# A change to a kernel

A Trainium2 kernel in raw Bass. Each change is traced through the code before it is run; then its result is given, and at the end why.

## The inputs

From the reference program:

~~~python
D_MODEL = 1024
BATCH = 1
SEQ = 512
DEPTH = 2
HEAD_DIM = 64
NSA_HEADS = 8
NSA_KV_HEADS = 2
NSA_GROUP = NSA_HEADS // NSA_KV_HEADS
SB_HEADS = 8
CMP_BLOCK = 32
CMP_STRIDE = 16
SLC_BLOCK = 64
SLC_TOPK = 16
WINDOW = 512
WIN_QBLOCK = 128
SLC_QCHUNK = 64
SB_QBLOCK = 128
D_FF = 2816
CONV_WIDTH = 3
ROPE_THETA = 10000.0
RMS_EPS = 1e-6
NEG_INF = -1e30
FORCE_BONUS = 1e4
NSA_WIDTH = NSA_HEADS * HEAD_DIM
KV_WIDTH = NSA_KV_HEADS * HEAD_DIM
SB_WIDTH = SB_HEADS * HEAD_DIM
IN_SPLITS = (NSA_WIDTH, 6 * KV_WIDTH, 3 * NSA_HEADS, 3 * SB_WIDTH, 2 * D_MODEL)
IN_WIDTH = sum(IN_SPLITS)
DEPTH_2 = 1
NA_HEADS = 8
NA_WIDTH = NA_HEADS * HEAD_DIM
NA_ROWS = 8
NA_COLS = 16
GRID_W = 64
DIL_PAIRS = ((128, 1), (512, 4), (2048, 16))
NB_GROUPS = len(DIL_PAIRS)
NB_HEADS_PER_GROUP = 4
NB_HEADS = NB_GROUPS * NB_HEADS_PER_GROUP
NB_WIDTH = NB_HEADS * HEAD_DIM
ALIBI_MAX_EXP = 8.0
LOCAL_QBLOCK = 64
N_IN = 3 * NA_WIDTH + 3 * NB_WIDTH + 2 * D_MODEL
NORM_EPS = 1e-6
def setup_inputs(seed=0):
    out = dict(first_inputs(seed))
    for name, value in second_inputs(seed + 1).items():
        if name != "x":
            out[name + "_2"] = value
    return out
def setup_inputs(seed=0):
    import zlib
    import numpy as np
    out = dict(_drawn_inputs(seed))
    spreads = {}
    factors = {'ck_pe': 28.492,
     'ck_b1': 48.519,
     'cv_pe': 4.859,
     'cv_b1': 7.888,
     'conv_b': 4.051,
     'g_post_ffn': 3.237,
     'ffn1_pre_g_2': 3.345,
     'ffn1_post_g_2': 4.931,
     'na_rpb_2': 2.773,
     'mix_post_g_2': 2.782,
     'ffn2_pre_g_2': 3.945,
     'ffn2_post_g_2': 5.8}
    for name, (base, spread) in spreads.items():
        noise = np.random.default_rng([zlib.crc32(name.encode()), seed]).standard_normal(out[name].shape)
        drawn = base * np.exp(spread * noise) if base else spread * noise
        out[name] = jnp.asarray(drawn.astype(out[name].dtype))
    for name, factor in factors.items():
        out[name] = (out[name] * factor).astype(out[name].dtype)
    return out
~~~

## The kernel

This version passes the check below. Parts that the changes do not touch are left out, as marked.

~~~python
import concourse.bass as bass
from concourse import mybir
from contextlib import ExitStack
import numpy as np
P = 128
T = 512
D = 1024
KT = D // P
TT = T // P
HD = 64
FF = 2816
FT = FF // P
# ... lines 13 to 52 left out
        to, (at, n) = (c, CONST_COLS[name]) if name in CONST_COLS else (c2, CONST2_COLS[name])
# ... lines 54 to 83 left out
def build(nc, A, consts, consts2, toep, out):
# ... lines 85 to 89 left out
    with ctx:
        def sem(name):
            return ctx.enter_context(nc.semaphore(name))
        def keep(name, shape, dt=f32):
            return ctx.enter_context(nc.sbuf_tensor(name, shape, dt))
# ... lines 95 to 100 left out
        negones = keep("negones", [P, P])
# ... lines 102 to 115 left out
        ident = C("ident")
        class Region:
            def __enter__(self):
                self.stack = ExitStack()
                self.stack.__enter__()
                return self
            def get(self, name, shape, dt=f32):
                return self.stack.enter_context(nc.sbuf_tensor(name, shape, dt))
            def __exit__(self, *a):
                self.stack.__exit__(*a)
        with Region() as r:
            branch = r.get("branch", [P, KT, T])
        hh = keep("hh", [P, KT, T], f32r)
        hl = keep("hl", [P, KT, T], f32r)
        with Region() as r:
            cosT = r.get("cosT", [P, T])
            sinT = r.get("sinT", [P, T])
            convc = r.get("convc", [P, CONVN])
            peT = r.get("peT", [P, DEPTH * 2, CMPL])
            cb1 = r.get("cb1", [P, DEPTH])
            with Region() as q:
                a1hi = q.get("a1hi", [P, FT, T], f32r)
                a1lo = q.get("a1lo", [P, FT, T], f32r)
            with Region() as q:
                posi = q.get("posi", [P, T], i32)
                ang = q.get("ang", [P, T])
                trn = q.get("trn", [P, T])
                trr = q.get("trr", [P, T])
                crows = q.get("crows", [88, 4, P])
                perows = q.get("perows", [CMPL, DEPTH * 2, P])
                xin = q.get("xin", [P, TT, D])
                grows = q.get("grows", [GAINS * KT, P])
            with Region() as q:
                onhi = q.get("onhi", [P, 4, T], f32r)
                onlo = q.get("onlo", [P, 4, T], f32r)
                with Region() as n:
                    nqT = n.get("nqT", [P, 4, T])
                    kT = n.get("kT", [P, 4, T])
                    kcT = n.get("kcT", [P, 2, NCMP])
                    vc = n.get("vc", [NCMP, 2, HD])
                    nv = n.get("nv", [P, TT, 4 * HD])
                    gate = n.get("gate", [P, TT, 24])
                    cs = n.get("cs", [P, 32, NCMP])
                    cstat = n.get("cstat", [P, 3, 32])
                    nstat = n.get("nstat", [P, 3, 64])
                    with Region() as m:
                        kvA = m.get("kvA", [P, 2, T])
                        kvB = m.get("kvB", [P, 2, T])
                        w1 = m.get("w1", [P, 2, CMPL, HD])
                        w2 = m.get("w2", [P, HD])
                        hid = m.get("hid", [P, 2 * NCMP])
                    with Region() as m:
                        nP = m.get("nP", [P, 3, 2, T])
                        nPT = m.get("nPT", [P, 2, 2, T])
                        sv = m.get("sv", [P, TT, 8 * HD])
                        skT = m.get("skT", [P, 4, T])
                        sqT = m.get("sqT", [P, 4, T])
                oshi = q.get("oshi", [P, 4, T], f32r)
# ... lines 174 to 180 stand in the diff
                    ylo = n.get("ylo", [P, KT, T], f32r)
                    ga = n.get("ga", [P, T])
                    gb = n.get("gb", [P, T])
        with Region() as r:
            with Region() as q:
                a2hi = q.get("a2hi", [P, FT, T], f32r)
                a2lo = q.get("a2lo", [P, FT, T], f32r)
            with Region() as q:
                cst2 = q.get("cst2", [P, CONST2_N])
                tab = q.get("tab", [P, 8, 8, BAND])
                with Region() as n:
                    bqT = n.get("bqT", [P, 3, 2, T])
                    bkT = n.get("bkT", [P, 3, 2, T])
                    with Region() as m:
                        bv0 = m.get("bv0", [P, 7, 4 * HD])
                        bv = m.get("bv", [P, 2, TT, 4 * HD])
                obhi = q.get("obhi", [P, 6, T], f32r)
                oblo = q.get("oblo", [P, 6, T], f32r)
                with Region() as n:
                    aqT = n.get("aqT", [P, 4, T])
                    akT = n.get("akT", [P, 4, T])
                oahi = q.get("oahi", [P, 4, T], f32r)
                oalo = q.get("oalo", [P, 4, T], f32r)
                with Region() as n:
                    ob = n.get("ob", [P, 6, T])
                with Region() as n:
                    av = n.get("av", [P, 7, 8 * HD])
                    with Region() as m:
                        bstat = m.get("bstat", [P, 3, 48])
                        lse = m.get("lse", [P, 48])
                        with Region() as k:
                            dtab0 = k.get("dtab0", [P, 4, 3 * P])
                            dtab = k.get("dtab", [P, 8, P])
                            bP = k.get("bP", [P, 3, 2, WIN])
                            bPT = k.get("bPT", [P, 2, 2, WIN])
                        with Region() as k:
                            lseT = k.get("lseT", [4, 3, T])
                            alp = k.get("alp", [4, 3, T])
                            mz = k.get("mz", [4, 2, T])
                    with Region() as m:
                        avT = m.get("avT", [P, 4, T])
                        namask_bf = m.get("namask_bf", [P, 3, 32], bf16)
                        aP = m.get("aP", [P, 3, 2, WIN])
                        aPT = m.get("aPT", [P, 2, 2, WIN])
                        astat = m.get("astat", [P, 3, 32])
                with Region() as n:
                    y2hi = n.get("y2hi", [P, KT, T], f32r)
                    y2lo = n.get("y2lo", [P, KT, T], f32r)
                    ga2 = n.get("ga2", [P, T])
                    gb2 = n.get("gb2", [P, T])
        with Region() as r:
            ostage = r.get("ostage", [P, TT, D])
        def C2(name):
            at, n = CONST2_COLS[name]
            return cst2[:, at:at + n]
        pair = [ctx.enter_context(nc.psum_tensor(f"pair{i}", [P, 2, 512], f32)) for i in range(4)]
        bank = [pair[i // 2][:, i % 2, :] for i in range(8)]
        RSTD = bank[4]
        SQUARES = bank[5]
        NORM = [bank[6], bank[7]]
        YSUM = bank[6]
        w_loaded = [sem("w_loaded0"), sem("w_loaded1")]
        hi_ready = sem("hi_ready")
        lo_ready = sem("lo_ready")
        tile_done = sem("tile_done")
        dve_read = sem("dve_read")
        SEMS = {}
        for name in """const_in const2_in start_in table_in pos_in gains_in zeros_set toep_zero toep_filled
            start_x gains_t gains_set tables_t tables_copied ang_ready sin_done tables_ready negones_set
            x_ready sq_done sq_used sum_done rstd_done h_set hh_ready h_ready
            rs_ready rope_done k_exchanged cmp_in kvAB_ready v_ready v_ready_dve gateT_set gate_t gate_ready
            cmp_hid cmp_act cmp_out cmp_ready cs_done cs_masked cs_exp cs_probs
            nsa_scores nsa_max nsa_exp nsa_scaled nsa_transposed nsa_copied nsa_pv nsa_ohi nsa_ofree
            sqk_act sqk_dve z_done l_done L_ready Ls_ready arg_done w_ready spv_done so_hi so_lo
            gates_set y_set y2_hi y_ready
            aff_done conv_done gelu_done act_mul act_hi_done act_ready
            aqk_act aqk_dve av_turned av_act av_dve tab_in namask_set na_scores na_biased na_exp na_scaled na_transposed na_copied na_pv na_ohi na_ofree
            bqk_act bqk_dve dtab_set dil_scores dil_biased dil_exp dil_scaled dil_transposed dil_copied dil_pv ob_copied ln_done lse_ready lseT_done lseT_ready mx_ready aexp_done
            alpha_ready alpha_b alpha_used ob_hi ob_ready out_t out_ca out_cd out_st""".split():
            SEMS[name] = sem(name)
        S = type("Named", (), SEMS)
        NSA = [step for t in range(4) for step in [(t, None, None)] + [(t, b, i) for b in range(2) for i in range(TT)]]
        NSA_SCORES = [k for k, step in enumerate(NSA) if step[1] is not None]
# ... lines 264 to 272 stand in the diff
        NA_UNITS = [(DEPTH * VL + u // 2, u % 2) for u in range(47, 53)]
        def dil_cols(k, g, t, tiles):
            by_head = bstat[:, k, 16 * g + 8 * t:16 * g + 8 * t + 8].rearrange("p (h i) -> p h i", i=TT)
            return by_head[:, :, tiles[0]:tiles[-1] + 1]
        block = ctx.enter_context(nc.Block())
        w_in, w_in2 = A["w_in"], A["w_in_2"]
        @block.sync
        def _(sp):
            def unit(v, s, parts):
                sp.wait_ge(lo_ready, 2 * v + s + 1)
                for dst, src in parts:
                    sp.dma_start(dst, src).then_inc(w_loaded[s], 16)
            def wide(W, c0, s):
                src = W.rearrange("(k p) c -> p k c", p=P)[:, :, bass.ds(c0, 256)]
                dst = raw[:, s, :].rearrange("p (k c) -> p k c", k=8)
                return [(dst[:, 0:4], src[:, 0:4]), (dst[:, 4:8], src[:, 4:8])]
            def twin(Wa, ca, Wb, cb, s):
                dst = raw[:, s, :].rearrange("p (k t c) -> p k t c", k=8, t=2)
                return [(dst[:, :, i], W.rearrange("(k p) c -> p k c", p=P)[:, :, bass.ds(c, P)])
                        for i, (W, c) in enumerate(((Wa, ca), (Wb, cb)))]
            def half_rows(W, m, half, s):
                src = W[half * FH * P:(half + 1) * FH * P, bass.ds(m * P, P)].rearrange("(k p) c -> p k c", p=P)
                dst = raw[:, s, 0:FH * P].rearrange("p (k c) -> p k c", k=FH)
                return [(dst[:, 0:6], src[:, 0:6]), (dst[:, 6:FH], src[:, 6:FH])]
            def gated(W, c0, Wp, kp, m, s):
                dst = raw[:, s, 0:(KT + kp) * P].rearrange("p (k c) -> p k c", k=KT + kp)
                return [(dst[:, 0:KT], W.rearrange("(k p) c -> p k c", p=P)[:, :, bass.ds(c0, P)]),
                        (dst[:, KT:KT + kp], Wp.rearrange("(k p) c -> p k c", p=P)[:, :, bass.ds(m * P, P)])]
            sp.dma_start(cst[:, :], consts).then_inc(S.const_in, 16)
            for i in range(TT):
                sp.dma_start(xin[:, i, :], A["x"][0, i * P:(i + 1) * P, :]).then_inc(S.start_in, 16)
            sp.dma_start(posi[:, :], A["positions"].broadcast_to([P, T])).then_inc(S.pos_in, 16)
            norms = [("g_pre_mix", 0), ("g_post_mix", 0), ("g_pre_ffn", 0), ("g_post_ffn", 0),
                     ("g_pre_mix", 1), ("g_post_mix", 1), ("g_pre_ffn", 1), ("g_post_ffn", 1),
                     ("ffn1_pre_g_2", 0), ("ffn1_post_g_2", 0), ("mix_pre_g_2", 0), ("mix_post_g_2", 0),
                     ("ffn2_pre_g_2", 0), ("ffn2_post_g_2", 0)]
            for n, (name, l) in enumerate(norms):
                sp.dma_start(grows[n * KT:(n + 1) * KT, :], A[name][l].rearrange("(k p) -> k p", p=P)).then_inc(S.gains_in, 16)
            with sp.Fori(0, DEPTH) as l:
                v0 = l * VL
                W = w_in[l]
                for i in range(2):
                    unit(v0, i, wide(W, 256 * i, i))
                unit(v0 + 1, 0, wide(W, 512, 0))
                unit(v0 + 1, 1, twin(W, 768, W, 1024, 1))
                unit(v0 + 2, 0, twin(W, 896, W, 1152, 0))
                sp.wait_ge(S.x_ready, KT * (2 * l + 1))
                sp.wait_ge(S.tables_ready, 1)
                for kv, name in enumerate(("ck", "cv")):
                    for d in range(2):
                        sp.dma_start(w1[d * HD:(d + 1) * HD, kv], A[name + "_w1"][l].rearrange("(p d) h -> d p h", d=HD)).then_inc(S.cmp_in, 16)
# ... lines 324 to 394 left out
        def _(act):
# ... lines 396 to 484 left out
            with act.Fori(0, DEPTH) as l:
# ... lines 486 to 533 left out
                act.wait_ge(S.cmp_out, l + 1)
                act.activation(kcT[:, 0], bank[4][:, 0:NCMP], ACT.Copy)
                for g in range(2):
                    act.activation(kcT[(1 - g) * HD:(2 - g) * HD, 1], bank[4][g * HD:(g + 1) * HD, 0:NCMP], ACT.Copy)
                act.activation(vc[:, :, :], bank[4][0:NCMP, 64:192].rearrange("p (a c) -> p a c", a=2), ACT.Copy).then_inc(S.cmp_ready, 1)
                sb_qk(1, 1)
                for s in range(2):
                    tile(v0 + 5, s, 0)
                    act.activation(sv[:, 0:2, s * 256:(s + 1) * 256], bank[2 * s][:, :].rearrange("p (i c) -> p i c", i=2), ACT.Copy).then_inc(S.sqk_act, 1)
                    upper(v0 + 6, s)
                    if s == 0:
                        act.wait_ge(S.cs_masked, l + 1)
                        act.activation(cs[:, :, :], cs[:, :, :], ACT.Exp).then_inc(S.cs_exp, 1)
                def nsa_exp(a):
                    i = NSA[NSA_SCORES[a]][2]
                    w = (i + 1) * P
                    act.wait_ge(S.nsa_max, NA_ * l + a + 1)
                    if a >= 3:
                        act.wait_ge(S.nsa_transposed, NK * l + NSA_SCORES[a - 3] + 1)
                    for hf in range(2):
                        o = act.activation(nP[:, a % 3, hf, 0:w], pair[a % 2][:, hf, 0:w], ACT.Exp,
                                           bias=nstat[:, 0, 2 * a + hf:2 * a + hf + 1], accum_out=nstat[:, 1, 2 * a + hf:2 * a + hf + 1])
                    o.then_inc(S.nsa_exp, 1)
                def nsa_copy(k):
                    w = (NSA[k][2] + 1) * P
                    act.wait_ge(S.nsa_transposed, NK * l + k + 1)
                    if k >= 2:
                        act.wait_ge(S.nsa_pv, NK * l + k - 1)
                    act.activation(nPT[:, k % 2, :, 0:w], pair[2][:, :, 0:w], ACT.Copy).then_inc(S.nsa_copied, 1)
                def nsa_upper(t):
                    act.wait_ge(S.nsa_pv, NK * l + 9 * t + 9)
                    act.activation(onhi[:, t], bank[6 + t % 2][:, :], ACT.Copy).then_inc(S.nsa_ohi, 1)
                nsa_exp(0)
                for k in range(NK):
                    if k in NSA_AT:
                        if NSA_AT[k] + 1 < NA_:
                            nsa_exp(NSA_AT[k] + 1)
                        nsa_copy(k)
                    if k % 9 == 2 and k > 9:
                        nsa_upper(k // 9 - 1)
                nsa_upper(3)
                act.preload_act_table_set("natural_log_exp_and_others")
                def sb_softplus(n):
                    w = sb_step(n)[2]
                    e = sE[n % 2][:, :, 0:w]
                    act.wait_ge(S.z_done, SBN * l + n + 1)
                    if n >= 2:
                        act.wait_ge(S.L_ready, SBN * l + n - 1)
                    act.activation(e, pair[n % 3][:, :, 0:w], ACT.Abs)
                    act.drain()
                    act.activation(e, e, ACT.Exp, scale=-1.0)
# ... lines 585 to 591 stand in the diff
                    if n + 1 < SBN:
                        sb_softplus(n + 1)
                    w = sb_step(n)[2]
                    act.wait_ge(S.arg_done, SBN * l + n + 1)
# ... lines 596 to 603 stand in the diff
                out_proj(v0 + 14, 0, 4 * l + 1)
                pre_norm(4 * l + 2, 2 * l + 1)
                with act.Fori(0, FH) as i:
                    for s in range(2):
                        v = v0 + 16 + i
                        f = 2 * i + s
                        for mt, dst in ((0, tg), (1, tu)):
                            tile(v, s, mt)
                            if mt == 1:
                                upper(v + 1, s)
                            act.wait_ge(S.act_ready, FT * l + f + 1)
                            at = 176 * l + f + FT * mt
                            act.activation(dst[:, 0], bank[2 * s + mt][:, :], ACT.Identity,
                                           bias=convc[:, bass.ds(at + 132, 1)], scale=convc[:, bass.ds(at + 88, 1)]).then_inc(S.aff_done, 1)
                        act.wait_ge(S.conv_done, 2 * FT * l + 2 * f + 1)
                        act.activation(tg[:, 1], tg[:, 0], ACT.Gelu_apprx_tanh).then_inc(S.gelu_done, 1)
                        act.wait_ge(S.act_mul, FT * l + f + 1)
                        act.activation(a1hi[:, bass.ds(f, 1)].rearrange("p o t -> p (o t)"), tu[:, 1], ACT.Copy).then_inc(S.act_hi_done, 1)
                down(v0 + 27, 0, 4 * l + 3)
                pre_norm(4 * l + 4, 2 * l + 2)
            act.wait_ge(S.toep_zero, 16)
            act.dma_start(bass.AP(tensor=toep.tensor, offset=1, ap=[[TOEP, 120], [BAND + 1, 16], [1, 31]]),
                          bass.AP(tensor=A["na_rpb_2"].tensor, offset=0, ap=[[31, 120], [0, 16], [1, 31]])).then_inc(S.toep_filled, 16)
            v2 = DEPTH * VL
            zero = lambda c: 0
            def ffn2(u0, n, m, f0):
                if n > 4 * DEPTH:
                    pre_norm(n, m)
                with act.Fori(0, FH) as i:
                    for q in range(2):
                        v, s = v2 + i + (u0 + q) // 2, (u0 + q) % 2
                        f = f0 + 2 * i + q
                        tile(v, s, 0)
                        act.wait_ge(S.act_ready, f + 1)
                        act.activation(tg[:, 0], bank[2 * s][:, :], ACT.Silu).then_inc(S.gelu_done, 1)
                        upper(v + 1, s)
                        act.wait_ge(S.act_mul, f + 1)
                        act.activation(a2hi[:, bass.ds(2 * i + q, 1)].rearrange("p o t -> p (o t)"), tu[:, 1], ACT.Copy).then_inc(S.act_hi_done, 1)
            ffn2(0, 8, 4, DEPTH * FT)
            down(v2 + 11, 0, 9)
            pre_norm(10, 5)
            def dil_exp(a):
                g, t, i, tiles = DIL[a]
                n = WIN // len(tiles) if g else WIN
                act.wait_ge(S.dil_biased, a + 1)
                for hf in range(2):
                    for m, i in enumerate(tiles):
                        col = 16 * g + 4 * (2 * t + hf) + i
                        pr = bP[:, a % 3, hf, m * P:m * P + n]
                        o = act.activation(pr, pr, ACT.Exp, scale=-1.0, bias=bstat[:, 0, col:col + 1], accum_out=bstat[:, 1, col:col + 1])
                o.then_inc(S.dil_exp, 1)
# ... lines 655 to 690 left out
            for a in range(ND):
# ... lines 692 to 694 left out
                if a - 1 in DIL_END:
                    back_in_order(DIL_END.index(a - 1))
# ... lines 697 to 788 left out
        def _(dve):
# ... lines 790 to 806 left out
            def add_square(n, k, slot, first):
# ... lines 808 to 810 left out
                else:
                    dve.tensor_tensor(acc[:, :], acc[:, :], sq[:, slot], ALU.add).then_inc(S.sq_used, 1)
            def post_norm(n, scale):
                dve.drain()
                dve.wait_ge(S.rstd_done, n + 1)
                for k0 in range(0, KT, 2):
# ... lines 817 to 820 left out
                    for k in (k0, k0 + 1):
                        dve.scalar_tensor_tensor(x[:, k], NORM[k % 2][:, :], scale, x[:, k], ALU.mult, ALU.add).then_inc(S.x_ready, 1)
                    dve.drain()
            def down(v, s0, n):
                with dve.Fori(0, KT // 2) as i:
                    for q in range(2):
# ... lines 827 to 832 left out
                        dve.tensor_tensor(acc[:, :], acc[:, :], sq[:, q], ALU.add).then_inc(S.sq_used, 1)
# ... lines 834 to 844 left out
            def merged(v, s, yn, hi, lo, gab):
# ... lines 846 to 850 left out
                dve.tensor_tensor(YSUM[:, :], tmp[:, 0], tmp[:, 1], ALU.add).then_inc(S.y_set, 1)
# ... lines 852 to 859 left out
            dve.memset(negones[:, :], -1.0).then_inc(S.negones_set, 1)
# ... lines 861 to 874 left out
            def reduced(dst, turn, add):
                dve.tensor_scalar(trn[:, :], ang[:, :], 1.0 / TWO_PI, turn, ALU.mult, ALU.add)
                dve.drain()
                dve.tensor_scalar(trn[:, :], trn[:, :], ROUND, None, ALU.add)
# ... lines 879 to 881 left out
                for part in TURN_PARTS:
                    dve.drain()
                    dve.scalar_tensor_tensor(dst[:, :], trn[:, :], -part, src[:, :], ALU.mult, ALU.add)
                    src = dst
                dve.drain()
                if add:
                    dve.tensor_scalar(dst[:, :], dst[:, :], add, None, ALU.add)
# ... lines 889 to 897 left out
            with dve.Fori(0, DEPTH) as l:
# ... lines 899 to 901 left out
                def roped(v, s, mt, scale, out, last_read):
# ... lines 903 to 910 left out
                    dve.tensor_tensor(out, tmp[:, 0], tmp[:, 1], ALU.add).then_inc(S.rope_done, 1)
# ... lines 912 to 918 left out
                def with_pe(dst, src, kv, first):
                    pe_row = peT[:, bass.ds(2 * l + kv, 1), first:first + 16].broadcast_to([P, CMPL, 16])
                    return dve.tensor_tensor(dst.rearrange("p (n c) -> p n c", c=16), src.rearrange("p (n c) -> p n c", c=16), pe_row, ALU.add)
# ... lines 922 to 948 left out
                for b in range(2):
                    dve.tensor_tensor(cs[:, :].rearrange("p (t g i) c -> p g t i c", g=2, i=TT)[:, b],
                                      bank[4 + b][:, :].rearrange("p (h i c) -> p h i c", h=4, i=TT)[:, :, :, 0:NCMP], madd, ALU.add)
# ... lines 952 to 960 left out
                dve.tensor_reduce(cstat[:, 1], cs[:, :, :], AX.X, ALU.add)
                dve.drain()
                dve.reciprocal(cstat[:, 2], cstat[:, 1])
                dve.tensor_tensor(cs[:, :, :].rearrange("p (h i) c -> p h i c", i=TT), cs[:, :, :].rearrange("p (h i) c -> p h i c", i=TT), mmul, ALU.mult)
                dve.drain()
                dve.wait_ge(S.gate_ready, l + 1)
                dve.tensor_tensor(cstat[:, 2].rearrange("p (h i) -> p h i", i=TT), cstat[:, 2].rearrange("p (h i) -> p h i", i=TT),
                                  gate[:, :, :].rearrange("p i (h b) -> p h i b", b=3)[:, :, :, 0], ALU.mult)
                dve.drain()
                dve.tensor_tensor(cs[:, :, :], cs[:, :, :], over(2), ALU.mult)
                dve.drain().then_inc(S.cs_probs, 1)
                sb_v(1)
                def nsa_max(a):
                    w = (NSA[NSA_SCORES[a]][2] + 1) * P
                    dve.wait_ge(S.nsa_scores, NA_ * l + a + 1)
                    dve.tensor_reduce(nstat[:, 0, 2 * a:2 * a + 2], pair[a % 2][:, :, 0:w], AX.X, ALU.max, negate=True).then_inc(S.nsa_max, 1)
                def nsa_scale(a):
                    t, b, i = NSA[NSA_SCORES[a]]
                    w = (i + 1) * P
                    dve.wait_ge(S.nsa_exp, NA_ * l + a + 1)
                    dve.reciprocal(nstat[:, 2, 2 * a:2 * a + 2], nstat[:, 1, 2 * a:2 * a + 2])
                    dve.drain()
                    for hf in range(2):
                        pr = nP[:, a % 3, hf, 0:w]
                        g0 = 3 * (2 * t + hf) + 1 + b
                        o = dve.tensor_scalar(pr, pr, nstat[:, 2, 2 * a + hf:2 * a + hf + 1], gate[:, i, g0:g0 + 1], ALU.mult, ALU.mult)
                    o.then_inc(S.nsa_scaled, 1)
                def cmp_copy(k):
                    dve.wait_ge(S.nsa_transposed, NK * l + k + 1)
                    if k >= 2:
                        dve.wait_ge(S.nsa_pv, NK * l + k - 1)
                    dve.tensor_copy(nPT[0:NCMP, k % 2, :, :], pair[2][0:NCMP, :, :]).then_inc(S.nsa_copied, 1)
                def nsa_lower(t):
                    dve.wait_ge(S.nsa_ohi, 4 * l + t + 1)
                    dve.tensor_tensor(onlo[:, t], bank[6 + t % 2][:, :], onhi[:, t].bitcast(f32), ALU.subtract).then_inc(S.nsa_ofree, 1)
                nsa_max(0)
                nsa_max(1)
                for k in range(NK):
                    if k in NSA_AT:
                        nsa_scale(NSA_AT[k])
                        if NSA_AT[k] + 2 < NA_:
                            nsa_max(NSA_AT[k] + 2)
                    else:
                        cmp_copy(k)
                    if k % 9 == 3 and k > 9:
                        nsa_lower(k // 9 - 1)
                nsa_lower(3)
                def sb_sums(n):
                    t, j, w = sb_step(n)
                    dve.drain()
# ... lines 1011 to 1031 stand in the diff
                           ylo[:, bass.ds(m, 1)].rearrange("p o t -> p (o t)"), (ga, gb))
                dve.wait_ge(S.toep_zero, 16)
                out_proj(v0 + 14, 0, 4 * l + 1)
                post_norm(4 * l + 1, 1.0)
                pre_norm(4 * l + 2, 2 * l + 1)
                with dve.Fori(0, FH) as i:
                    for s in range(2):
                        v = v0 + 16 + i
                        f = 2 * i + s
                        for mt, dst in ((0, tg), (1, tu)):
                            tile(v, s, mt)
                            at = 176 * l + f + FT * mt
                            dve.wait_ge(S.aff_done, 2 * FT * l + 2 * f + mt + 1)
                            ps = bank[2 * s + mt]
                            dve.scalar_tensor_tensor(dst[:, 0, 1:T], ps[:, 0:T - 1], convc[:, bass.ds(at + 44, 1)], dst[:, 0, 1:T], ALU.mult, ALU.add)
                            dve.drain()
                            o = dve.scalar_tensor_tensor(dst[:, 0, 2:T], ps[:, 0:T - 2], convc[:, bass.ds(at, 1)], dst[:, 0, 2:T], ALU.mult, ALU.add)
                            o.then_inc(S.conv_done, 1)
                        dve.drain().then_inc(dve_read, 1)
                        dve.wait_ge(S.gelu_done, FT * l + f + 1)
                        dve.tensor_tensor(tu[:, 1], tg[:, 1], tu[:, 0], ALU.mult).then_inc(S.act_mul, 1)
                        dve.wait_ge(S.act_hi_done, FT * l + f + 1)
                        dve.tensor_tensor(a1lo[:, bass.ds(f, 1)].rearrange("p o t -> p (o t)"), tu[:, 1],
                                          a1hi[:, bass.ds(f, 1)].rearrange("p o t -> p (o t)").bitcast(f32), ALU.subtract).then_inc(S.act_ready, 1)
                dve.memset(acc[:, :], 0.0)
                down(v0 + 27, 0, 4 * l + 3)
                post_norm(4 * l + 3, 1.0)
                pre_norm(4 * l + 4, 2 * l + 2)
            v2 = DEPTH * VL
            zero = lambda c: 0
            def ffn2(u0, n, m, f0):
                if n > 4 * DEPTH:
                    pre_norm(n, m)
                with dve.Fori(0, FH) as i:
                    for q in range(2):
                        v, s = v2 + i + (u0 + q) // 2, (u0 + q) % 2
                        f = f0 + 2 * i + q
                        tile(v, s, 1)
                        dve.wait_ge(S.gelu_done, f + 1)
                        dve.tensor_tensor(tu[:, 1], bank[2 * s + 1][:, :], tg[:, 0], ALU.mult).then_inc(S.act_mul, 1)
                        dve.drain().then_inc(dve_read, 1)
                        dve.wait_ge(S.act_hi_done, f + 1)
                        dve.tensor_tensor(a2lo[:, bass.ds(2 * i + q, 1)].rearrange("p o t -> p (o t)"), tu[:, 1],
                                          a2hi[:, bass.ds(2 * i + q, 1)].rearrange("p o t -> p (o t)").bitcast(f32), ALU.subtract).then_inc(S.act_ready, 1)
                dve.memset(acc[:, :], 0.0)
            ffn2(0, 8, 4, DEPTH * FT)
            down(v2 + 11, 0, 9)
            post_norm(9, 0.5)
            pre_norm(10, 5)
            def dil_bias(a):
                g, t, i, tiles = DIL[a]
# ... lines 1083 to 1086 left out
                for hf in range(2):
                    for m, i in enumerate(tiles):
# ... lines 1089 to 1092 left out
                        o = dve.tensor_tensor_reduce(bP[:, a % 3, hf, m * P:m * P + n], pair[(a + 1) % 2][:, hf, m * P:m * P + n], far,
                                                     -1.0, 3e38, ALU.add, ALU.min, bstat[:, 0, col:col + 1])
# ... lines 1095 to 1134 left out
            def na_bias(a):
# ... lines 1136 to 1140 left out
                for hf in range(2):
                    o = dve.tensor_tensor_reduce(aP[:, a % 3, hf].rearrange("p (c r) -> p c r", r=8), pair[(a + 1) % 2][:, hf, 0:WIN].rearrange("p (c r) -> p c r", r=8),
                                                 tab[:, 2 * t + hf, :, off:off + 32].rearrange("p r c -> p c r"), -1.0, 3e38, ALU.add, ALU.min, astat[:, 0, 2 * a + hf:2 * a + hf + 1])
# ... lines 1144 to 1147 left out
            for u, (v, s) in enumerate(NA_UNITS):
# ... lines 1149 to 1176 left out
                if u == 1:
                    dve.wait_ge(S.aexp_done, 1)
                    dve.tensor_tensor(mz[:, 1], alp[:, 0], alp[:, 1], ALU.add)
                    dve.drain()
                    dve.tensor_tensor(mz[:, 1], mz[:, 1], alp[:, 2], ALU.add)
# ... lines 1182 to 1225 left out
        def _(pe):
# ... lines 1227 to 1280 left out
            def variance(n):
                pe.wait_ge(S.sq_used, KT * n + KT)
                pe.matmul(SQUARES[:, :], negones[:, :], acc[:, :], start=True, stop=True).then_inc(S.sum_done, 2)
            def variance_of_x(n):
                for k in range(KT):
                    pe.wait_ge(S.sq_done, KT * n + k + 1)
                    pe.matmul(SQUARES[:, :], negones[:, :], sq[:, k % 2], start=k == 0, stop=k == KT - 1).then_inc(S.sq_used, 1)
# ... lines 1288 to 1325 left out
            with pe.Fori(0, DEPTH) as l:
# ... lines 1327 to 1378 left out
                def nsa_score(a):
# ... lines 1380 to 1383 left out
                    for hf in range(2):
                        rows = slice(hf * HD, (hf + 1) * HD)
                        pe.matmul(pair[a % 2][:, hf, 0:w], nqT[rows, t, i * P:(i + 1) * P],
                                  kT[rows, b + (2 if hf != t // 2 else 0), 0:w], start=True, stop=False)
                    for hf in range(2):
                        o = pe.matmul(pair[a % 2][:, hf, i * P:w], ident_bf[:, :], causal_bf[:, :], start=False, stop=True)
                    o.then_inc(S.nsa_scores, 1)
                def nsa_transpose(k):
# ... lines 1392 to 1394 left out
                    if b is None:
                        pe.wait_ge(S.cs_probs, l + 1)
                        for hf in range(2):
                            for i in range(TT):
                                o = pe.transpose(pair[2][0:NCMP, hf, i * P:(i + 1) * P], cs[:, (2 * t + hf) * TT + i, :], ident)
                    else:
                        a = NSA_AT[k]
                        pe.wait_ge(S.nsa_scaled, NA_ * l + a + 1)
                        for hf in range(2):
                            for j in range(i + 1):
                                o = pe.transpose(pair[2][:, hf, j * P:(j + 1) * P], nP[:, a % 3, hf, j * P:(j + 1) * P], ident)
                    o.then_inc(S.nsa_transposed, 1)
                def nsa_values(k):
                    t, b, i = NSA[k]
                    pe.wait_ge(S.nsa_copied, NK * l + k + 1)
                    ob_ = bank[6 + t % 2]
                    if b is None:
                        if t >= 2:
                            pe.wait_ge(S.nsa_ofree, 4 * l + t - 1)
                        for hf in range(2):
                            o = pe.matmul(ob_[hf * HD:(hf + 1) * HD, :], vc[:, t // 2, :], nPT[0:NCMP, k % 2, hf, :], start=True, stop=False)
                    else:
                        at = b * 2 * HD + (t // 2) * HD
                        for j in range(i + 1):
                            for hf in range(2):
                                o = pe.matmul(ob_[hf * HD:(hf + 1) * HD, i * P:(i + 1) * P], nv[:, j, at:at + HD],
                                              nPT[:, k % 2, hf, j * P:(j + 1) * P], start=False, stop=b == 1 and i == TT - 1 and j == i)
                    o.then_inc(S.nsa_pv, 1)
                pe.wait_ge(S.sqk_act, 6 * l + 5)
                pe.wait_ge(S.sqk_dve, 6 * l + 5)
                nsa_score(0)
                pe.wait_ge(S.sqk_act, 6 * l + 6)
                pe.wait_ge(S.sqk_dve, 6 * l + 6)
                nsa_score(1)
                pe.wait_ge(S.v_ready, l + 1)
                pe.wait_ge(S.v_ready_dve, l + 1)
                for k in range(-1, NK):
                    if k + 1 in NSA_AT and NSA_AT[k + 1] + 2 < NA_:
                        nsa_score(NSA_AT[k + 1] + 2)
                    if k + 1 < NK:
                        nsa_transpose(k + 1)
                    if k >= 0:
                        nsa_values(k)
                def z_scores(n):
                    t, j, w = sb_step(n)
                    if n >= 3:
                        pe.wait_ge(S.w_ready, SBN * l + n - 2)
                    for hf in range(2):
                        rows = slice(hf * HD, (hf + 1) * HD)
                        pe.matmul(pair[n % 3][:, hf, 0:w], skT[rows, t, j * P:(j + 1) * P], sqT[rows, t, j * P:T], start=True, stop=False)
                    for hf in range(2):
                        o = pe.matmul(pair[n % 3][:, hf, 0:P], ident_bf[:, :], strict_bf[:, :], start=False, stop=True)
                    o.then_inc(S.z_done, 1)
                def z_minus_sums(n):
# ... lines 1449 to 1457 stand in the diff
                def sb_values(n):
                    t, j, w = sb_step(n)
                    ob_ = bank[6 + t % 2]
                    if j == TT - 1:
                        if t >= 2:
                            pe.wait_ge(S.so_lo, 4 * l + t - 1)
                        else:
                            pe.wait_ge(S.nsa_ofree, 4 * l + 3 + t)
                        add_zeros(6 + t % 2, True)
                    pe.wait_ge(S.w_ready, SBN * l + n + 1)
                    for hf in range(2):
                        h = 2 * t + hf
                        o = pe.matmul(ob_[hf * HD:(hf + 1) * HD, j * P:T], sv[:, j, h * HD:(h + 1) * HD], sW[:, n % 3, hf, 0:w], start=False, stop=j == 0)
                    o.then_inc(S.spv_done, 1)
                pe.wait_ge(S.nsa_exp, NA_ * (l + 1))
                z_scores(0)
                z_scores(1)
                pe.wait_ge(S.nsa_copied, NK * (l + 1))
                z_scores(2)
                for n in range(SBN):
                    z_minus_sums(n)
                    if n >= 1:
                        sb_values(n - 1)
                        if n + 2 < SBN:
                            z_scores(n + 2)
                sb_values(SBN - 1)
                with pe.Fori(0, KT) as m:
                    pe.wait_ge(S.w_ready, SBN * (l + 1))
                    gated(v0 + 6 + m, 0, (onhi, onlo), 4)
                    pe.wait_ge(S.so_lo, 4 * l + 4)
                    gated(v0 + 6 + m, 1, (oshi, oslo), 4)
                for i in range(4):
                    two_tiles(v0 + 14 + i // 2, i % 2, (yhi, ylo), (lambda k: pe.wait_ge(S.y_ready, 8 * l + k + 1)) if i == 0 else None)
                variance(4 * l + 1)
                variance_of_x(4 * l + 2)
                with pe.Fori(0, FH) as i:
                    for s in range(2):
                        two_tiles(v0 + 16 + i, s, H, h_tiles(2 * l + 1) if s == 0 else None)
                down(v0 + 27, 0, a1hi, a1lo, FT * (l + 1))
                variance(4 * l + 3)
                variance_of_x(4 * l + 4)
            v2 = DEPTH * VL
            zero = lambda c: 0
            def ffn2_up(u0, n, m):
                if n > 4 * DEPTH:
                    variance_of_x(n)
                with pe.Fori(0, FH) as i:
                    for q in range(2):
                        two_tiles(v2 + i + (u0 + q) // 2, (u0 + q) % 2, H, h_tiles(m) if q == 0 else None)
            ffn2_up(0, 8, 4)
            down(v2 + 11, 0, a2hi, a2lo, FT * (DEPTH + 1))
# ... lines 1509 to 1517 left out
            def dil_score(a):
# ... lines 1519 to 1521 left out
                for m, i in enumerate(tiles):
                    k0, n = (BAND_KEY[i], WIN) if g == 0 else (P * i, P)
                    for hf in range(2):
                        rows = slice(hf * HD, (hf + 1) * HD)
                        o = pe.matmul(pair[(a + 1) % 2][:, hf, m * P:m * P + n], bqT[rows, g, t, i * P:(i + 1) * P], bkT[rows, g, t, k0:k0 + n], start=True, stop=True)
# ... lines 1527 to 1578 left out
            def na_score(a):
# ... lines 1580 to 1582 left out
                for hf in range(2):
                    rows = slice(hf * HD, (hf + 1) * HD)
                    pe.matmul(pair[(a + 1) % 2][:, hf, 0:WIN], aqT[rows, t, i * P:(i + 1) * P], akT[rows, t, 8 * NA_COL[i]:8 * NA_COL[i] + WIN], start=True, stop=False)
                for hf in range(2):
                    mask = namask_bf[:, NA_KIND[i]].rearrange("p (c o) -> p c o", o=1).broadcast_to([P, 32, 8])
                    o = pe.matmul(pair[(a + 1) % 2][:, hf, 0:WIN].rearrange("p (c r) -> p c r", r=8), ident_bf[:, :], mask, start=False, stop=True)
# ... lines 1589 to 1711 left out
~~~

## The check

Each version is built for the chip and then run in the instruction-level simulator with its race detector on. The run must end, and the outputs must be finite and agree with the reference within bounds. A version can fail by a data race, a semaphore race, a deadlock, NaN or inf, wrong values, a read of memory that it has not written, or a refusal by the build. The simulator fills memory that was never written with NaN and refuses most reads of bytes that still belong to an earlier tile.

## Change 1, to the kernel above

~~~diff
--- before.py
+++ after.py
@@ -174,7 +174,7 @@
                 oslo = q.get("oslo", [P, 4, T], f32r)
                 with Region() as n:
                     sL = n.get("sL", [P, 2, 2, T])
-                    sLs = n.get("sLs", [P, 3, 2, 3 * P])
+                    sLs = n.get("sLs", [P, 4, 2, 3 * P])
                     sW = n.get("sW", [P, 3, 2, T])
                 with Region() as n:
                     yhi = n.get("yhi", [P, KT, T], f32r)
@@ -264,9 +264,16 @@
         NSA_AT = {k: a for a, k in enumerate(NSA_SCORES)}
         NK, NA_ = len(NSA), len(NSA_SCORES)
         SBN = 4 * TT
+        SB = [(0, 3), (0, 2), (0, 1), (1, 3), (0, 0), (1, 2), (1, 1), (2, 3), (1, 0), (2, 2), (2, 1), (3, 3), (2, 0), (3, 2), (3, 1), (3, 0)]
+        SB_END = [SB.index((t, 0)) for t in range(4)]
         def sb_step(n):
-            j = TT - 1 - n % TT
-            return n // TT, j, T - j * P
+            t, j = SB[n]
+            return t, j, T - j * P
+        def sb_before(n):
+            t, j = SB[n]
+            return SB.index((t, j + 1))
+        def sb_sums_until(n):
+            return sum(j > 0 for t, j in SB[:n + 1])
         DIL = [(0, t, i, (i,)) for t in range(2) for i in range(TT)] + [(g, t, 2 * u, (2 * u, 2 * u + 1)) for g in (1, 2) for t in range(2) for u in range(2)]
         ND, DIL_END = len(DIL), (4, 8, 10, 12, 14, 16)
         DIL_UNITS = [(DEPTH * VL + u // 2, u % 2) for u in range(38, 47)]
@@ -585,7 +592,7 @@
                     act.drain()
                     act.activation(e, e, ACT.Ln, bias=1.0).then_inc(S.l_done, 1)
                 def sb_upper(t):
-                    act.wait_ge(S.spv_done, SBN * l + TT * t + TT)
+                    act.wait_ge(S.spv_done, SBN * l + SB_END[t] + 1)
                     act.activation(oshi[:, t], bank[6 + t % 2][:, :], ACT.Copy).then_inc(S.so_hi, 1)
                 sb_softplus(0)
                 for n in range(SBN):
@@ -596,8 +603,8 @@
                     if n >= 3:
                         act.wait_ge(S.spv_done, SBN * l + n - 2)
                     act.activation(sW[:, n % 3, :, 0:w], pair[n % 3][:, :, 0:w], ACT.Exp).then_inc(S.w_ready, 1)
-                    if n % TT == 2 and n > TT:
-                        sb_upper(n // TT - 1)
+                    if n - 2 in SB_END:
+                        sb_upper(SB_END.index(n - 2))
                 sb_upper(3)
                 with act.Fori(0, KT) as m:
                     merge(v0 + 6 + m, 0, yhi[:, bass.ds(m, 1)].rearrange("p o t -> p (o t)"), (ga, gb), 8 * l + m)
@@ -1011,21 +1018,21 @@
                     dve.wait_ge(S.l_done, SBN * l + n + 1)
                     if n >= 2:
                         dve.wait_ge(S.arg_done, SBN * l + n - 1)
-                    L, Ls = sL[:, n % 2], sLs[:, n % 3]
+                    L, Ls = sL[:, n % 2], sLs[:, n % 4]
                     dve.scalar_tensor_tensor(L[:, :, 0:w], pair[n % 3][:, :, 0:w], 0.0, sE[n % 2][:, :, 0:w], ALU.max, ALU.add).then_inc(S.L_ready, 1)
                     if j > 0:
                         dve.drain()
                         o = dve.tensor_copy(Ls[:, :, 0:P], L[:, :, 0:P])
                         if j < TT - 1:
-                            o = dve.tensor_tensor(Ls[:, :, P:w], L[:, :, P:w], sLs[:, (n - 1) % 3, :, 0:w - P], ALU.add)
+                            o = dve.tensor_tensor(Ls[:, :, P:w], L[:, :, P:w], sLs[:, sb_before(n) % 4, :, 0:w - P], ALU.add)
                         o.then_inc(S.Ls_ready, 1)
                 def sb_lower(t):
                     dve.wait_ge(S.so_hi, 4 * l + t + 1)
                     dve.tensor_tensor(oslo[:, t], bank[6 + t % 2][:, :], oshi[:, t].bitcast(f32), ALU.subtract).then_inc(S.so_lo, 1)
                 for n in range(SBN):
                     sb_sums(n)
-                    if n % TT == 3 and n > TT:
-                        sb_lower(n // TT - 1)
+                    if n - 3 in SB_END:
+                        sb_lower(SB_END.index(n - 3))
                 sb_lower(3)
                 with dve.Fori(0, KT) as m:
                     merged(v0 + 6 + m, 0, 8 * l + m, yhi[:, bass.ds(m, 1)].rearrange("p o t -> p (o t)"),
@@ -1449,9 +1456,9 @@
                     t, j, w = sb_step(n)
                     pe.wait_ge(S.L_ready, SBN * l + n + 1)
                     if j < TT - 1:
-                        pe.wait_ge(S.Ls_ready, (TT - 1) * 4 * l + (TT - 1) * t + TT - 1 - j)
+                        pe.wait_ge(S.Ls_ready, (TT - 1) * 4 * l + sb_sums_until(sb_before(n)))
                         for hf in range(2):
-                            pe.matmul(pair[n % 3][:, hf, P:w], negones[:, :], sLs[:, (n - 1) % 3, hf, 0:w - P], start=False, stop=True, skip_group_check=True)
+                            pe.matmul(pair[n % 3][:, hf, P:w], negones[:, :], sLs[:, sb_before(n) % 4, hf, 0:w - P], start=False, stop=True, skip_group_check=True)
                     for hf in range(2):
                         o = pe.matmul(pair[n % 3][:, hf, 0:w], C("negtri"), sL[:, n % 2, hf, 0:w], start=False, stop=True, skip_group_check=True)
                     o.then_inc(S.arg_done, 1)
~~~

### Trace

1. The diff, hunk by hunk.
- `sLs` goes from 3 to 4 slots, still declared before `sW`.
- The `SB` order table, `SB_END`, `sb_before` and `sb_sums_until` are new. `sb_step` reads the table, so every SB unit changes its (t, j, w).
- ACT `sb_upper` waits on `spv_done` at `SB_END[t] + 1`, and its place in the loop moves.
- DVE uses `sLs` slot n % 4 and carries from slot `sb_before(n) % 4`. The place of `sb_lower` moves.
- PE `z_minus_sums` writes its `Ls_ready` value in another way and changes its `sLs` slot.

2. Table by hand: 0(0,3) 1(0,2) 2(0,1) 3(1,3) 4(0,0) 5(1,2) 6(1,1) 7(2,3) 8(1,0) 9(2,2) 10(2,1) 11(3,3) 12(2,0) 13(3,2) 14(3,1) 15(3,0). All 16 pairs occur once. `SB_END` is [4, 8, 12, 15]. `sb_before` gives 1→0, 2→1, 4→2, 5→3, 6→5, 8→6, 9→7, 10→9, 12→10, 13→11, 14→13, 15→14, so the distance is 1 or 2. For j = 3 the lookup would raise, but both users sit under `j < TT - 1`.

3. Is a slot of `sLs` overwritten while PE reads it? Step n writes slot n % 4, last used by step n-4, whose latest reader is step n-2. DVE first waits `arg_done` >= SBN*l + n - 1, which is the increment of `z_minus_sums(n-2)`. For n = 6, slot 2 belonged to step 2 and was read by step 4; the wait is for 5 increments, so step 4 is done. The wait covers distance 2.

4. `Ls_ready` values: DVE increments once per step with j > 0, namely 0, 1, 2, 3, 5, 6, 7, 9, 10, 11, 13, 14, twelve in all, matching (TT-1)*4. Step 4 waits for `sb_sums_until(2)` = 3, step 8 for `sb_sums_until(6)` = 6, step 15 for 12. Each is the count after the producing write. On DVE the carried slot was written one or two steps earlier, with `dve.drain()` at the head of `sb_sums` and another before the copy.

5. Can interleaved t values collide in banks 6 and 7? t = 1 starts at n = 3 in bank 7 while t = 0 finishes in bank 6. t = 2 starts at n = 7 in bank 6 and waits `so_lo` >= 4l+1. DVE runs `sb_lower(0)` at n = 7, after ACT's `sb_upper(0)` at n = 6, which needs `spv_done` 5 from `sb_values(4)`. PE issues `sb_values(4)` after `z_minus_sums(5)`, so ACT is not blocked for ever. t = 3 starts at n = 11 and needs `so_lo` 2, given by `sb_lower(1)` at n = 11. The last trips are `sb_upper(2)` at n = 14, `sb_lower(2)` at n = 15, then the explicit calls for t = 3. No cycle appears.

6. Space and placement of the larger `sLs`. It is now 4*2*384*4 = 12288 bytes against 9216. sL + sLs + sW = 8192 + 12288 + 12288 = 32768 bytes, below the sibling region yhi, ylo, ga, gb at 36864, so the peak does not grow. That does not settle who else is live at those addresses. `sv`, `skT` and `sqT` are allocated in an earlier closed region, yet PE reads them during the SB phase.

7. Offsets from the end of `onlo`, with regions released as a stack. Earlier region: nqT 0–8192, kT to 16384, kcT 248 (NCMP = 31), vc 512, nv 4096, gate 384, cs 3968, cstat 384, nstat 768, so m starts at 16384 + 10360 = 26744. nP 12288 ends at 39032, nPT 8192 at 47224. sv therefore occupies 47224–55416, then skT, sqT. Later region: oshi 0–8192, oslo 8192–16384, sL to 24576. Before the change sLs ended at 33792 and sW at 46080, below sv by about 1144 bytes. Now sLs ends at 36864 and sW runs 36864–49152. The overlap with sv is about 1928 bytes. Rounding kcT up to 256 moves sv by only 8 bytes.

8. Which elements? Slot 2 of sW begins at 45056, and its half hf = 1 covers 47104–49152. With that rounding, column c of that half, from 32 on, is `sv[:, 0, c - 32]`. Thus `sv[:, 0, 0:480]` lies under `sW[:, 2, 1, 32:512]`. Slots 0 and 1 end at 45056 and are clear.

9. Are those bytes live? ACT fills them with `act.activation(sv[:, 0:2, ...])` before the SB phase. At n = 2, (0,1), w = 384, ACT writes `sW[:, n % 3, :, 0:w]`, which replaces `sv[:, 0, 0:352]` with exponentials. PE `sb_values(4)`, j = 0, reads `sv[:, 0, h * HD:(h + 1) * HD]` for h = 0, 1, columns 0 to 127. All are already replaced, so the values are wrong but finite.

10. Is there an unordered pair too? At n = 5, w = 256, ACT writes slot 2 again, covering `sv[:, 0, 0:224]`. Its waits are `arg_done` >= 6 and `spv_done` >= n - 2 = 3. The first comes from `z_minus_sums(5)`, which PE issues before `sb_values(4)`; the second only covers `sb_values(2)`. `sb_upper(0)`, which would wait for 5, is called at n = 6. So ACT's write at n = 5 and PE's read of `sv[:, 0, 0:128]` in `sb_values(4)` are ordered by nothing. The Trainium skill's overview says engines run in parallel and unsynchronised access to the same memory is a hazard.

11. Other pairs: at n = 8, w = 512, ACT writes slot 2 and `sb_values(8)` reads `sv[:, 0, 128:256]` after `w_ready` 9, ordered but corrupt. At n = 11, w = 128, the write touches columns 0 to 95, with heads 0 and 1 finished. `skT` starts at about 55416 and is clear. The later ylo also crosses sv, but only in the merge phase after all SB values.

12. Weighing: the step order, counts, slots and banks hold. The extra slot pushes sW into the live head of `sv`. This gives corrupted values on every schedule and, at n = 5 against `sb_values(4)`, an ACT write and PE read with no order. The race detector should meet that pair in the first layer, well before the output comparison. The forecast is a data race, with wrong values as the fallback. It rests on stack placement, which the nested regions imply.

Verdict before the run: it fails with a data race (chance of passing: 5 in 100).

### Result

The version read memory that it had not written, or went out of bounds.

~~~text
RuntimeError: Attempt to read data for sbuf tensor sv (id: 58) accessed memory that's potentially conflicting with
  - sW (line 123, 
~~~

## Trying a fix

Steps 7 to 9 found this fault. The message names a read of `sv` and, before it is cut, `sW`; step 7 puts `sv` at 47224 and the end of `sW` at 49152. A repair must separate these roughly 1928 bytes; moving `sv`, `skT` and `sqT` up keeps the fourth slot.

~~~diff
--- before.py
+++ after.py
@@ -168,4 +168,5 @@
                         nP = m.get("nP", [P, 3, 2, T])
                         nPT = m.get("nPT", [P, 2, 2, T])
+                        m.get("sv_base", [P, 482])
                         sv = m.get("sv", [P, TT, 8 * HD])
                         skT = m.get("skT", [P, 4, T])
~~~

A spacer of 482 floats adds 1928 bytes, so `sv` starts at 49152 or slightly higher, where `sW` ends. `skT` and `sqT` stay above it, and `sqT` ends near 73728. With `onhi` and `onlo` below, that is 90112 bytes, equal to `a1hi` and `a1lo`; rounding of allocations may add some tens of bytes. The step order, waits and slot distances held in the trace. Left-out lines and the exact space limit are the remaining risk. Chance of passing: 86 in 100.

The patched version passed the check.

The run confirms that the build accepts the spacer and that neither the refused read nor a race shows in the simulator; the patched version was not run on a chip. The patch cures the fault and keeps the new order and the fourth slot. It gives up 1928 bytes inside the region, and the exact fit leaves almost no gap: a further growth of `sLs` or `sW` needs a larger `sv_base`. The printed lines show no second place with the same slip; the left-out lines were not checked for one.

## Why change 1 failed

The refused read is most likely the one in `sb_values(4)`. The rule comes from the check: most reads of a tensor are refused where another tensor has since written its bytes.

The `w_ready` wait puts the write of n = 2 before that read on every schedule, so the corruption does not depend on timing. Before the change the three-slot `sLs` ended `sW` about 1144 bytes below `sv`, and only this gap protected the values. By the code, a chip would multiply exponentials in place of values: harm, not run.

The trace in hindsight. The overlap, its arithmetic and the destroyed columns in steps 7 to 9 recount correctly; the failure class is what went wrong. Step 9 closed with "so the values are wrong but finite", without applying the stated check, which refuses most reads of bytes that belong to another tensor.

Step 12 then ranked a possible event above a certain one: "The race detector should meet that pair in the first layer". The pair of step 10, ACT at n = 5 against PE in `sb_values(4)`, is truly unordered, because `spv_done` >= 3 covers only `sb_values(2)`. Yet its PE half is the very read that is already illegal. Whether the detector would report that pair was not run. The check's wording and the n = 2 write would have given the refused read beforehand.

The unordered pair is absent from the patched version, since the two tensors no longer meet there. Step 1 overstates the reordering with "every SB unit changes its (t, j, w)": against the old formula only n = 3, 4, 7, 8, 11 and 12 change, and the other ten steps keep theirs. Step 1 is also wrong that the places of `sb_upper` and `sb_lower` in the loop move: the old and the new conditions both call them at n = 6, 10, 14 and at n = 7, 11, 15 for t = 0, 1, 2. Only the `spv_done` value in `sb_upper` changes, from 4, 8, 12 to 5, 9, 13 for these t within a layer. The verdict does not rest on either statement. Steps 2 to 5, on the new order, counts, slots and banks, hold on recount.

To carry over. When a tensor in a stacked region grows, add up the byte ranges of that tensor and of everything allocated after it against tensors of closed regions that are still read. If an ordered write lands on one of them before its read, the refused read is the likely result, ahead of a race with a write that is issued only after that read.
